# A change to a kernel

A Trainium2 kernel in raw Bass. Each change is traced through the code before it is run; then its result is given, and at the end why.

## The inputs

From the reference program:

~~~python
D_MODEL = 1024
BATCH = 1
SEQ = 256
DEPTH = 2
N_MIXERS = 4
F32 = jnp.float32
ROPE_THETA = 10000.0
DEEPNORM_ALPHA = (2.0 * DEPTH) ** 0.25
DEEPNORM_BETA = (8.0 * DEPTH) ** -0.25
LN_EPS = 1e-5
NEG_INF = -1e30
D_FF = ((8 * D_MODEL + 3 * 256 - 1) // (3 * 256)) * 256
RWKV_HEAD_DIM = 64
RWKV_HEADS = D_MODEL // RWKV_HEAD_DIM
RWKV_LORA_DECAY = 64
RWKV_LORA_ICLR = 64
RWKV_LORA_GATE = 128
RWKV_GN_EPS = 64e-5
GDN_HEAD_DIM = 128
GDN_HEADS = D_MODEL // GDN_HEAD_DIM
GDN_CONV = 4
GDN_CHUNK = 64
GDN_QKV = 3 * GDN_HEADS * GDN_HEAD_DIM
GDN_PROJ = 4 * GDN_HEADS * GDN_HEAD_DIM + 2 * GDN_HEADS
DIFF_HEADS = 8
DIFF_HEAD_DIM = D_MODEL // (2 * DIFF_HEADS)
ATTN_Q_BLOCK = 128
SWA_HEAD_DIM = 64
SWA_Q_HEADS = D_MODEL // SWA_HEAD_DIM
SWA_KV_HEADS = SWA_Q_HEADS // 8
SWA_WINDOW = 128
SWA_QKV = (SWA_Q_HEADS + 2 * SWA_KV_HEADS) * SWA_HEAD_DIM
N_META = 16
BLOCK = 128
SSD_HEADS = 8
SSD_HEAD_DIM = 64
SSD_D = SSD_HEADS * SSD_HEAD_DIM
SSD_GROUPS = 2
SSD_STATE = 64
def setup_inputs(seed=0):
    out = dict(first_inputs(seed))
    for name, value in second_inputs(seed + 1).items():
        if name != "x":
            out[name + "_2"] = value
    return out
def setup_inputs(seed=0):
    import zlib
    import numpy as np
    out = dict(_drawn_inputs(seed))
    spreads = {}
    factors = {'rwkv_w1': 8.0,
     'rwkv_w2': 8.0,
     'rwkv_a0': 5.752,
     'rwkv_k_k': 4.178,
     'rwkv_gn_g': 8.0,
     'rwkv_gn_b': 8.0,
     'gdn_norm_g': 8.0,
     'conv_b_2': 6.205,
     'd_skip_2': 8.0,
     'ssd_norm_g_2': 7.804,
     'fox_f_b_2': 27.984,
     'mla_q_norm_g_2': 8.0,
     'mla_kv_norm_g_2': 8.0}
    for name, (base, spread) in spreads.items():
        noise = np.random.default_rng([zlib.crc32(name.encode()), seed]).standard_normal(out[name].shape)
        drawn = base * np.exp(spread * noise) if base else spread * noise
        out[name] = jnp.asarray(drawn.astype(out[name].dtype))
    for name, factor in factors.items():
        out[name] = (out[name] * factor).astype(out[name].dtype)
    return out
~~~

## The kernel

This version passes the check below. Parts that the changes do not touch are left out, as marked.

~~~python
from contextlib import ExitStack
import numpy as np
import concourse.bass as bass
from concourse import mybir
ALU = mybir.AluOpType
ACT = mybir.ActivationFunctionType
F32 = mybir.dt.float32
F32R = mybir.dt.float32r
AX_X = mybir.AxisListType.X
P = 128
D = 1024
DT = D // P
SEQ = 256
META = 16
TALL = META + SEQ
# ... lines 16 to 25 left out
DECAY_SCALE = float(np.exp(-0.5))
BANKS = 8
PIECES = [(0, 1), (0, 0)] + [(0, q) for q in range(2, 6)] + [(1, q) for q in range(6)]
FIRST = 2
# ... lines 30 to 95 left out
    cols, at = {}, 0
    def add(name, n):
        nonlocal at
        cols[name] = at
# ... lines 100 to 127 left out
    parts, cols, at = [], {}, 0
# ... lines 129 to 133 left out
        cols[name] = at
# ... lines 135 to 181 left out
        self.sent, self.taken, self.last = {}, {}, None
    def sig(self, sem):
        self.sent[sem] = self.sent.get(sem, 0) + 1
        self.last = (sem, self.sent[sem])
        return sem
    def nth(self, sem, n=1):
        self.taken[sem] = self.taken.get(sem, 0) + n
        return self.taken[sem]
def first_and_second_block(nc, stream, ada, params, consts, xin, cin, meta, out):
# ... lines 191 to 193 left out
    PC = param_columns()
    CC, _ = constants()
    nv, na, ng = nc.vector, nc.scalar, nc.gpsimd
    with ExitStack() as ctx:
        def sb(name, shape):
            return ctx.enter_context(nc.sbuf_tensor(name, shape, F32))
        def sem(name):
            return ctx.enter_context(nc.semaphore(name))
# ... lines 202 to 212 left out
        arena = over("arena", [P, SLOTS, DT, TALL], F32, arena_at)
# ... lines 214 to 217 left out
        par = sb("par", [P, PC["_n"]])
# ... lines 219 to 225 left out
        small = sb("small", [P, 3, TALL])
        silu_t = sb("silu_t", [P, 2, TALL])
        XX = sb("XX", [P, 4, 2, P])
        ZZ = sb("ZZ", [P, 4, P])
        TOK = sb("TOK", [P, 2, 3, P])
        AZ = sb("AZ", [P, 2, 2, P])
        PP = sb("PP", [P, 4, P])
        cols = sb("cols", [P, 64])
# ... lines 234 to 236 left out
        WL = sb("WL", [P, DT, 4])[:, :, :]
        bank = [ctx.enter_context(nc.psum_tensor(f"bank{b}", [P, 512], F32)) for b in range(BANKS)]
        slab_loaded = [sem(f"slab_loaded{s}") for s in range(RING)]
        slab_used = sem("slab_used")
        inputs_loaded, cond_loaded, consts_loaded = sem("inputs_loaded"), sem("cond_loaded"), sem("consts_loaded")
        ada_loaded = [sem(f"ada_loaded{n}") for n in range(HIGHS)]
        ada_used, first_piece, later_piece = sem("ada_used"), sem("first_piece"), sem("later_piece")
# ... lines 244 to 250 left out
        vstep, astep, pool_step = sem("vector_step"), sem("scalar_step"), sem("pool_step")
        full = {r: [sem(f"bank{b}_full_for_{r}") for b in range(BANKS)] for r in ("vector", "scalar")}
        full_for_vector, full_for_scalar = full["vector"], full["scalar"]
        free = {r: [sem(f"bank{b}_free_by_{r}") for b in range(BANKS)] for r in ("vector", "scalar")}
# ... lines 255 to 264 left out
        lerp_ready, lerp_used = sem("lerp_ready"), sem("lerp_used")
        v2p, a2p = sem("vector_result_for_tensor"), sem("scalar_result_for_tensor")
        v2a, a2v = sem("vector_result_for_scalar"), sem("scalar_result_for_vector")
        p2v = sem("tensor_done_for_vector")
        masks_loaded, late_loaded = sem("compact_masks_loaded"), sem("late_constants_loaded")
# ... lines 270 to 275 stand in the diff
        inverse_step = [sem(f"inverse_step{g}") for g in range(2)]
        sides_ready, solved_ready = sem("solve_sides_ready"), sem("solved_ready")
        state_ready = sem("chunk_state_ready")
        conds_ready, rows_ready = sem("spread_cond_ready"), sem("piece_rows_ready")
        chunk_added = sem("chunk_added")
# ... lines 281 to 292 left out
        def slot(i):
            return arena[:, i]
        def tl(i, j, T=SEQ, t0=0):
            return arena[:, i, j, t0:t0 + T]
        def pc(name, j=0, rows=P, width=1):
            return par[0:rows, PC[name] + j:PC[name] + j + width]
        def cm(name, w=P, off=0, rows=P, r0=0):
            return con[r0:rows, CC[name] + off:CC[name] + off + w]
        ident = cm("ident")
# ... lines 302 to 319 left out
        PKT = XX[:, :, :, :].rearrange("p a b f -> p (a b f)")[:, 0:864].rearrange("p (n f) -> p n f", n=2)
# ... lines 321 to 330 left out
        def mask64(name, w=64):
            return masks[:, CC[name] - CC["_n"]:CC[name] - CC["_n"] + w]
        GRAM = flat(3, 0, 2048).rearrange("p (g e c s f) -> p g e c s f", g=2, e=2, c=2, s=2)
        XR = XX.rearrange("p a b f -> p (a b f)").rearrange("p (g e c x f) -> p g e c x f", g=2, e=2, c=2, x=2)
        ZR = ZZ.rearrange("p a f -> p (a f)").rearrange("p (g u f) -> p g u f", g=2, u=4)
        late = con[:, CC["_late"]:CC["_n"]]
        CONDS = silu_t.rearrange("p a t -> p (a t)")[:, 0:32 * DT].rearrange("p (k m) -> p k m", k=DT)
        HALF = AZ.rearrange("p a b f -> p a (b f)")
# ... lines 339 to 346 left out
        LRAW = flat(8, 1536, 2048).rearrange("p (g u f) -> p g u f", g=2, u=4)
        EE = spare[:, 0:8 * 432].rearrange("p (h f) -> p h f", h=8)
        ebeta = WL.rearrange("p a b -> p (a b)")[:, 0:16]
        TOKENS = (TOK, late[:, 0:768].rearrange("p (c n f) -> p c n f", c=2, n=3))
# ... lines 351 to 356 stand in the diff
            return slice(P * tau + 64 * cc, P * tau + 64 * cc + 64)
        def half_rows(h):
            return slice(64 * h, 64 * h + 64)
        def xview(T):
# ... lines 361 to 364 left out
        def _(sp):
# ... lines 366 to 377 left out
            for dst, src in ((par[:, :], params), (arena[:, XAS, :, META:TALL], xin), (arena[:, US, :, 0:META], meta)):
                sp.dma_start(dst, src).then_inc(inputs_loaded, 16)
            for a in range(HIGHS, FIRST * PIECE_SLABS):
                ada_slab(a)
            slab(0)
            sp.dma_start(con[:, 0:CC["_late"]], consts[:, 0:CC["_late"]]).then_inc(consts_loaded, 16)
            sp.dma_start(masks, consts[:, CC["_n"]:CC["_all"]]).then_inc(masks_loaded, 16)
            for s in range(1, RING):
                slab(s)
            for s in range(RING, PROJ_SLABS + RING):
                slab(s)
                if s - RING < PROJECTION_PIECES * PIECE_SLABS:
                    ada_slab(FIRST * PIECE_SLABS + s - RING)
# ... lines 391 to 402 left out
        def _(eng):
# ... lines 404 to 406 left out
            def freed(b):
                r = prev[b] or "vector"
                n = pe.nth(free[r][b], 1 if prev[b] else 0)
                prev[b] = None
                return free[r][b], n
            def mm(o, l, r, start=True, stop_=True, hold=False):
                ins = nc.tensor.matmul(o, l, r, start=start, stop=stop_, skip_group_check=True)
                if owed and not hold:
                    ins.then_inc(owed.pop(0), 1)
                return ins
            def transpose_to(o, x, rows=P, hold=False):
                ins = nc.tensor.transpose(o, x, con[0:rows, CC["ident"]:CC["ident"] + rows])
# ... lines 419 to 421 left out
            def closing(b, reader):
                prev[b] = reader
                return full[reader][b]
# ... lines 425 to 488 left out
            def project(name, layer, n_tiles, k_tiles, rhs, T, banks, reader, n0=0, ready=None, final=False, freed_by=None):
                for n in range(n_tiles):
                    b = banks[n % len(banks)]
                    eng.wait_ge(*freed(b))
                    for k in range(k_tiles):
                        if n == 0 and ready is not None:
                            eng.wait_ge(ready, pe.nth(ready))
                        m = mm(bank[b][:, 0:T], w((name, layer, n0 + n, k)), rhs(k), k == 0,
                               k == k_tiles - 1, hold=k == k_tiles - 1)
                        if k == k_tiles - 1:
                            m.then_inc(closing(b, reader), 1)
                    prev[b] = freed_by or reader
                if final:
                    prev[b] = None
# ... lines 503 to 582 left out
            def row_sums(src_slot, b, reader, sel, width, wait=None):
                eng.wait_ge(*freed(b))
                for j in range(DT):
                    m = mm(bank[b][0:width, 0:SEQ], cm(sel, width, width * j), tl(src_slot, j), j == 0,
                           j == 7, hold=j == 7)
                    if j == 7:
                        m.then_inc(told(b, reader), 1)
            def spread(rows, sel, nrows, banks, close=closing):
                for j in range(DT):
                    b = banks[j // 2]
                    if j % 2 == 0:
                        eng.wait_ge(*freed(b))
                    m = mm(bank[b][:, 256 * (j % 2):256 * (j % 2) + SEQ], cm(sel, P, P * j, nrows), rows,
                           True, True, hold=j % 2)
                    if j % 2:
                        m.then_inc(close(b, "vector"), 1)
            def sum_piece(n, b, ready):
                eng.wait_ge(ready, pe.nth(ready))
                eng.wait_ge(*freed(b))
                for f in range(DT):
                    m = mm(bank[b][:, f:f + 1], acc[:, n % 2, P * f:P * f + P], one[:, :], True, True, hold=f == 7)
                    if f == 7:
                        m.then_inc(piece_summed, 1)
                prev[b] = "vector"
# ... lines 607 to 620 left out
            def sum_rows(n):
                eng.wait_ge(rows_ready, pe.nth(rows_ready))
                eng.wait_ge(*freed(7))
                for f in range(DT):
                    m = mm(bank[7][:, f:f + 1], acc[:, n % 2, P * (f % 4):P * (f % 4) + P], cm("own_half", 1, f // 4), True,
# ... lines 626 to 629 left out
            for n in range(FIRST):
                sum_piece(n, n, first_piece)
            U = lambda k: tl(US, k, SEQ, META)
            L = [lambda k: tl(2, k), lambda k: tl(3, k)]
            B4 = [0, 1, 2, 3]
            project("rwkv_k", 0, 8, 8, L[0], SEQ, B4, "scalar", ready=lerp_ready)
# ... lines 636 to 638 left out
            for k in range(8):
                wk = w(("w1a1", 0, 0, k))
                eng.wait_ge(lerp_ready, pe.nth(lerp_ready))
                m = mm(bank[4][0:64, 0:SEQ], wk[:, 0:64], L[1](k), k == 0, k == 7, hold=k == 7)
# ... lines 643 to 645 left out
            eng.wait_ge(lerp_ready, pe.nth(lerp_ready, 8))
            for k in range(8):
                wk = ring[:, ((at[0] - 8 + k) // BLOCKS) % RING, (at[0] - 8 + k) % BLOCKS, :]
                m = mm(bank[5][64:128, 0:SEQ], wk[:, 64:128], L[0](k), k == 0, k == 7, hold=k == 7)
# ... lines 650 to 652 left out
            eng.wait_ge(a2p, pe.nth(a2p, 2))
            for n in range(8):
                wk = w(("w2a2", 0, n, 0))
                b = 2 * (n % 2)
                eng.wait_ge(*freed(b))
# ... lines 658 to 664 stand in the diff
            owed.append(lerp_used)
            project("g1", 0, 1, 8, L[1], SEQ, [4], "scalar", ready=lerp_ready, final=True)
            eng.wait_ge(a2p, pe.nth(a2p))
# ... lines 668 to 685 stand in the diff
                    mm(bank[g][:, 256 + 64 * u:256 + 64 * u + 64], ident, mask64("ident64"), True, True)
            def turn_tokens(g, j):
                for tau in range(2):
                    b = 4 + tau
                    eng.wait_ge(*freed(b))
                    for n, s in enumerate((8, 4, 6, 5)):
                        m = transpose_to(bank[b][:, P * n:P * n + P], arena[:, s, j, P * tau:P * tau + P], hold=n == 3)
                        if n == 3:
                            m.then_inc(closing(b, "scalar"), 1)
            def grams(g, j):
# ... lines 696 to 698 left out
                for tau in range(2):
                    for src in range(2):
                        for cc in range(2):
                            for e in range(2):
# ... lines 703 to 706 left out
                                if last:
                                    m.then_inc(closing(banks[e], "vector"), 1)
            def turn_unit(g):
                eng.wait_ge(unit_ready[g], pe.nth(unit_ready[g]))
                for u in range(4):
                    for cc in range(2):
                        rows = half_rows(cc)
                        last = u == 3 and cc
                        m = mm(bank[g][rows, 64 * u:64 * u + 64], XR[rows, g, u // 2, u % 2, 1], ident[rows, rows], True,
# ... lines 716 to 772 left out
            def chunk_results(g):
# ... lines 774 to 777 left out
                four = [(e, cc) for cc in range(2) for e in range(2)]
                for tau in range(2):
# ... lines 780 to 782 left out
                    for e, cc in four:
                        mm(to(e, cc, o), S_[half_rows(cc), tau, e, 0:64], gram(e, cc, 0), True, True)
                    for e, cc in four:
                        mm(to(e, cc, o + 64), S_[half_rows(cc), tau, e, 64:P], gram(e, cc, 0), True, False)
                    for e, cc in four:
# ... lines 788 to 792 left out
                    states = [(e, cc) for e, cc in four if 2 * tau + cc < 3]
# ... lines 794 to 801 left out
                            last = tau and e
                            m = mm(to(e, cc, 320 + o), S_[half_rows(cc), tau, e, 0:64],
                                   T_[half_rows(cc), tau, 2, half_rows(e)], True, True, hold=last)
                            if last:
                                m.then_inc(full["vector"][CHUNK_BANKS[g][0]], 1)
# ... lines 807 to 813 stand in the diff
                for g in range(2):
                    turn_tokens(g, 2 * i + g)
                slab = PIECE_SLABS * (FIRST + PROJECTION_PIECES + 1 + i)
                for g in range(2):
# ... lines 818 to 825 left out
                sum_rows(FIRST + PROJECTION_PIECES + 1 + i)
# ... lines 827 to 834 left out
            def bonus_spread(q, b):
                eng.wait_ge(*freed(b))
                for e in range(2):
                    m = mm(bank[b][:, SEQ * e:SEQ * e + SEQ], cm("hselT", P, P * (2 * q + e)), small[:, 1, 0:SEQ],
                           True, True, hold=e)
                m.then_inc(closing(b, "vector"), 1)
            def less_mean(q):
                eng.wait_ge(v2p, pe.nth(v2p))
                for e in range(2):
                    m = mm(bank[q][:, SEQ * e:SEQ * e + SEQ], mask64("less_head_mean", P), tl(5, 2 * q + e), True, True, hold=e)
                m.then_inc(told(q, "scalar"), 1)
                prev[q] = "vector"
            def variance(q):
# ... lines 848 to 852 left out
                m.then_inc(closing(b, "scalar"), 1)
            prev[4] = None
            for c in (1, 2):
# ... lines 856 to 858 left out
                for j in range(DT):
                    for e in range(2):
# ... lines 861 to 864 left out
                        if last:
                            m.then_inc(closing(c, "vector"), 1)
# ... lines 867 to 871 left out
            for j in range(DT):
                b = B4[j % 4]
                eng.wait_ge(*freed(b))
                if j >= 4:
                    eng.wait_ge(v2p, pe.nth(v2p))
# ... lines 877 to 1227 left out
        def _(eng):
            a = Counts()
            act = na.activation
            def inverse_root(to, x, signal, scale=1.0):
                act(x, x, ACT.Ln, scale=scale).then_inc(a.sig(astep), 1)
                eng.wait_ge(*a.last)
                act(to, x, ACT.Exp, scale=-0.5).then_inc(a.sig(signal), 1)
# ... lines 1235 to 1258 left out
            def scaled(a_slab):
                at = a_slab % HIGHS
                eng.wait_ge(ada_loaded[at], 16 * (a_slab // HIGHS + 1))
                for half in range(2):
# ... lines 1263 to 1267 left out
                    act(to, ada_ring[:, at, half], ACT.Copy, scale=cond[:, k:k + 1]).then_inc(a.sig(ada_scaled), 1)
            def piece_rows(n):
                eng.wait_ge(ada_used, PIECE_SLABS * (n + 1))
                eng.wait_ge(piece_summed, n - 1)
                act(acc[:, n % 2, 0:512], bank[6][:, :], ACT.Copy).then_inc(a.sig(rows_ready), 1)
            def norm_out(n, T, signal=input_high_ready):
                t0 = xview(T)
                for j in range(DT):
                    eng.wait_ge(normed, a.nth(normed))
                    if n < len(STAGES):
                        act(input_high(STAGES[n], j, T), tl(9, j, T), ACT.Identity, bias=lnc[:, n, 1, j:j + 1],
                            scale=lnc[:, n, 0, j:j + 1]).then_inc(a.sig(signal), 1)
                        continue
                    act(tl(US, j, T, t0), tl(9, j, T), ACT.Identity, bias=lnc[:, n, 1, j:j + 1],
                             scale=lnc[:, n, 0, j:j + 1]).then_inc(a.sig(signal), 1)
            def ffn(n, T):
# ... lines 1284 to 1286 left out
                for f in range(FT):
                    eng.wait_ge(gate_full, a.nth(gate_full))
                    two_halves = f >= 2 and T == SEQ
                    if two_halves:
                        act(HALF[:, 0], bank[2 * (f % 3)][:, 0:T], ACT.Copy).then_inc(a.sig(half_out), 1)
# ... lines 1292 to 1296 left out
                    if two_halves:
                        eng.wait_ge(up_full, full_up)
                        act(HALF[:, 1], bank[2 * (f % 3) + 1][:, 0:T], ACT.Copy).then_inc(a.sig(half_out), 1)
# ... lines 1300 to 1308 left out
            def copies(n_tiles, banks, dst, func=ACT.Copy, T=SEQ, last=None, **kw):
                for n in range(n_tiles):
                    b = banks[n % len(banks)]
                    eng.wait_ge(full_for_scalar[b], a.nth(full_for_scalar[b]))
# ... lines 1313 to 1316 left out
            B4 = [0, 1, 2, 3]
            copies(8, B4, lambda n: tl(4, n))
            eng.wait_ge(full_for_scalar[4], a.nth(full_for_scalar[4]))
            act(small[0:64, 0, 0:SEQ], bank[4][0:64, 0:SEQ], ACT.Tanh).then_inc(a.sig(a2p), 1)
            eng.wait_ge(full_for_scalar[5], a.nth(full_for_scalar[5]))
            act(small[64:128, 0, 0:SEQ], bank[5][64:128, 0:SEQ], ACT.Copy).then_inc(a.sig(a2p), 1)
            for n in range(8):
                for half, dst in ((0, 5), (1, 6)):
# ... lines 1325 to 1335 stand in the diff
                act(tl(8, n), bank[b][:, 0:SEQ], ACT.Copy).then_inc(a.sig(free["scalar"][b]), 1)
                if n % 2:
                    scaled((FIRST + 2) * PIECE_SLABS + n // 2)
# ... lines 1339 to 1356 stand in the diff
                    for tau in range(2):
                        b = 4 + tau
                        eng.wait_ge(full_for_scalar[b], a.nth(full_for_scalar[b]))
                        act(TOKENS[g][:, tau], bank[b][:, 0:384].rearrange("p (n f) -> p n f", n=3), ACT.Copy).then_inc(a.sig(astep), 1)
                        act(SIDES[g][:, tau, :, 0:64], bank[b][:, 384:512].rearrange("p (n f) -> p n f", n=2), ACT.Copy).then_inc(a.sig(free["scalar"][b]), 1)
# ... lines 1362 to 1367 stand in the diff
                        b = FACTOR_BANKS[g][tau]
                        eng.wait_ge(full_for_scalar[b], a.nth(full_for_scalar[b]))
                        act(SIDES[g][:, tau, :, 64:P], bank[b][:, 0:P].rearrange("p (n f) -> p n f", n=2), ACT.Copy).then_inc(a.sig(sides_ready), 1)
                for g in range(2):
                    for tau in range(2):
                        b = FACTOR_BANKS[g][tau]
                        eng.wait_ge(full_for_scalar[b], a.nth(full_for_scalar[b]))
                        act(SOLVED[g][:, tau], bank[b][:, 0:256].rearrange("p (n f) -> p n f", n=2), ACT.Copy).then_inc(a.sig(solved_ready), 1)
                for g in range(2):
                    for cc in (1, 0):
# ... lines 1378 to 1380 left out
                        act(halves(5), bank[b][:, 0:256].rearrange("p (c q f) -> p c q f", c=2, q=2)[:, :, 1], ACT.Copy).then_inc(a.sig(astep), 1)
                        if cc:
                            act(tl(2, j)[:, 64:P], bank[b][:, 256:320], ACT.Copy).then_inc(a.sig(free["scalar"][b]), 1)
                        else:
                            act(halves(2), bank[b][:, 256:512].rearrange("p (c h f) -> p c h f", c=2, h=2)[:, :, 0], ACT.Copy).then_inc(a.sig(a2v if j == DT - 1 else free["scalar"][b]), 1)
            piece_rows(len(PIECES) - 2)
            na.preload_act_table_set("natural_log_exp_and_others")
            heads = lambda q: arena[:, 3, 2 * q:2 * q + 2, 0:SEQ]
            in_bank = lambda b: bank[b][:, :].rearrange("p (n f) -> p n f", n=2)
            for q in range(4):
                eng.wait_ge(full_for_scalar[q], a.nth(full_for_scalar[q]))
                act(heads(q), in_bank(q), ACT.Square).then_inc(a.sig(head_squared), 1)
            for q in range(4):
                b = 4 + q % 2
                eng.wait_ge(full_for_scalar[b], a.nth(full_for_scalar[b]))
                act(heads(q), in_bank(b), ACT.Ln, bias=cols[:, 60:61]).then_inc(a.sig(free["scalar"][b]), 1)
                eng.wait_ge(*a.last)
                act(heads(q), heads(q), ACT.Exp, scale=-0.5).then_inc(a.sig(head_scaled), 1)
# ... lines 1399 to 1404 left out
            eng.wait_ge(v2a, a.nth(v2a))
            def soft(r, T, alog):
                act(rows8(2, T, r), rows8(1, T, r), ACT.Abs).then_inc(a.sig(astep), 1)
                eng.wait_ge(*a.last)
                act(cols[0:r, 48:49], pc(alog, rows=r), ACT.Exp).then_inc(a.sig(astep), 1)
                act(rows8(2, T, r), rows8(2, T, r), ACT.Exp, scale=-1.0).then_inc(a.sig(a2v), 1)
            for n in range(24):
                b = n % 4
                if n == 3:
                    eng.wait_ge(full_for_scalar[4], a.nth(full_for_scalar[4]))
                    act(rows8(0), bank[4][0:8, 0:SEQ], ACT.Sigmoid).then_inc(a.sig(astep), 1)
                    eng.wait_ge(full_for_scalar[5], a.nth(full_for_scalar[5]))
                    act(rows8(1), bank[5][0:8, 0:SEQ], ACT.Identity, bias=pc("gdn_dtb", rows=8)).then_inc(a.sig(astep), 1)
                    eng.wait_ge(*a.last)
                    soft(8, SEQ, "gdn_alog")
                eng.wait_ge(v2a, a.nth(v2a))
                act(tl((2, 4, 5)[n // 8], n % 8), XX[:, b].rearrange("p a f -> p (a f)"), ACT.Silu).then_inc(a.sig(free["scalar"][b]), 1)
# ... lines 1422 to 1424 left out
            for c in range(4):
                t = slice(64 * c, 64 * c + 64)
                act(rows8(5)[:, t], rows8(4)[:, t], ACT.Exp, scale=-1.0,
                    bias=rows8(4)[:, 64 * c + 63:64 * c + 64]).then_inc(a.sig(a2p if c == 3 else astep), 1)
            eng.wait_ge(*a.last)
            act(slot(8)[:, :, 0:SEQ], slot(2)[:, :, 0:SEQ], ACT.Square).then_inc(a.sig(head_squared), 1)
# ... lines 1431 to 1452 left out
            for p in range(2):
# ... lines 1454 to 1465 left out
                for hb in range(4):
# ... lines 1467 to 1472 left out
                    for tau in range(2):
                        act(DTOK[:, 0, hb, tau], bank[b][:, 256 + P * tau:256 + P * tau + P], ACT.Copy,
                            scale=cols[:, 8 * tau + h:8 * tau + h + 1]).then_inc(a.sig(free["scalar"][b] if tau else astep), 1)
# ... lines 1476 to 1600 left out
        def _(eng):
# ... lines 1602 to 1718 left out
            def modulation(n, b):
# ... lines 1720 to 1722 left out
                nv.tensor_tensor(mods[:, i, at], bank[b][:, 0:DT], pc(f"ada_b{i}", 8 * q, width=DT), ALU.add).then_inc(v.sig(free["vector"][b]), 1)
# ... lines 1724 to 1759 left out
            for n in range(FIRST):
# ... lines 1761 to 1767 left out
            nv.tensor_tensor(slot(9)[:, :, 1:SEQ], u[:, :, 0:SEQ - 1], u[:, :, 1:SEQ], ALU.subtract).then_inc(v.sig(vstep), 1)
            nv.tensor_scalar(slot(9)[:, :, 0:1], u[:, :, 0:1], -1.0, None, ALU.mult).then_inc(v.sig(vstep), 1)
            eng.wait_ge(*v.last)
            def lerp(i, s):
                for j in range(DT):
                    nv.scalar_tensor_tensor(out=tl(s, j), in0=tl(9, j), scalar=pc("mu", 8 * i + j),
                                                 in1=tl(US, j, SEQ, META), op0=ALU.mult, op1=ALU.add).then_inc(v.sig(lerp_ready), 1)
# ... lines 1775 to 1777 left out
            nv.tensor_scalar(x, x, ALPHA, None, ALU.mult).then_inc(v.sig(vstep), 1)
            nv.tensor_scalar(arena[:, XAS, :, 0:META], arena[:, US, :, 0:META], ALPHA, None, ALU.mult).then_inc(v.sig(base_ready), 1)
            eng.wait_ge(lerp_used, v.nth(lerp_used))
            lerp(4, 2)
            eng.wait_ge(lerp_used, v.nth(lerp_used))
# ... lines 1783 to 1800 stand in the diff
            nv.tensor_tensor(S(4), S(4), S(3), ALU.mult).then_inc(v.sig(vstep), 1)
            eng.wait_ge(*v.last)
# ... lines 1803 to 1834 stand in the diff
                return ap.unsqueeze(1).to_broadcast([P, 4, w])
            def masked(g):
                for e in range(2):
                    b = GRAM_BANKS[g][e]
                    eng.wait_ge(full_for_vector[b], v.nth(full_for_vector[b]))
                    gram = bank[b][:, :].rearrange("p (n f) -> p n f", n=4)
                    nv.tensor_tensor(GRAM[:, g, e].rearrange("p c s f -> p (c s) f"), gram,
                                     four_units(mask64("before64", P), P), ALU.mult).then_inc(v.sig(vstep), 1)
                    nv.tensor_tensor(XR[:, g, e, :, 1], gram[:, 0:4:2, 0:64], over_tiles(mask64("first64"), 2, 64),
# ... lines 1844 to 1848 left out
            def middle(g, l):
                eng.wait_ge(full_for_vector[g], v.nth(full_for_vector[g]))
                nv.tensor_tensor(ZR[:, g], bank[g][:, 0:256].rearrange("p (u f) -> p u f", u=4),
                                 four_units(mask64(f"merge64_{l}"), 64), ALU.mult).then_inc(v.sig(middle_ready[g]), 1)
            def merged(g, l):
                eng.wait_ge(full_for_vector[2 + g], v.nth(full_for_vector[2 + g]))
# ... lines 1855 to 1858 left out
            def chunk_results(g, j):
                for cc in (1, 0):
                    b = CHUNK_BANKS[g][cc]
                    eng.wait_ge(full_for_vector[b], v.nth(full_for_vector[b]))
                    got = bank[b][:, 0:256].rearrange("p (c q f) -> p c q f", c=2, q=2)
                    mine = tl(7, j).rearrange("p (c h f) -> p c h f", c=2, h=2)[:, :, cc]
                    for tau in range(2):
                        c = 2 * tau + cc
                        if c in (1, 2):
                            nv.tensor_tensor(tl(9, j)[:, 64 * (c - 1):64 * c], bank[b][:, 320 + P * tau:384 + P * tau],
                                             mask64("ident64"), ALU.add).then_inc(v.sig(vstep), 1)
                    nv.tensor_tensor(mine, mine, got[:, :, 0], ALU.add).then_inc(v.sig(chunk_added), 1)
            modulation(FIRST + PROJECTION_PIECES, 7)
            for i in range(DT // 2):
                for g in range(2):
                    masked(g)
                for l in range(1, 6):
                    for g in range(2):
# ... lines 1877 to 1882 stand in the diff
            eng.wait_ge(*v.last)
            nv.memset(cols[:, 63:64], 0.0).then_inc(v.sig(scratch_done), 1)
            nv.tensor_tensor(HEAD_MEAN, ident, mask64("less_head_mean", P), ALU.subtract).then_inc(v.sig(vstep), 1)
            eng.wait_ge(a2v, v.nth(a2v))
            H = lambda c: arena[:, 2, :, 64 * c:64 * c + 64]
            wl = lambda c: WL[:, :, c:c + 1].to_broadcast([P, DT, 64])
            for c in range(3):
                if c:
                    eng.wait_ge(full_for_vector[c], v.nth(full_for_vector[c]))
# ... lines 1892 to 1894 left out
            for q, b in ((0, 4), (1, 5), (2, 7), (3, 3)):
                eng.wait_ge(full_for_vector[b], v.nth(full_for_vector[b]))
                nv.tensor_tensor(two(8, q), two(8, q), pair(b), ALU.mult).then_inc(v.sig(free["vector"][b]), 1)
            for j in range(DT):
                b = j % 4
                eng.wait_ge(full_for_vector[b], v.nth(full_for_vector[b]))
                nv.tensor_tensor(tl(5, j)[:, 64:256], tl(5, j)[:, 64:256], bank[b][:, 64:256], ALU.add).then_inc(v.sig(v2p), 1)
            gate = lambda j: tl(US, j, SEQ, META)
            eng.wait_ge(free["vector"][3], v.sent[free["vector"][3]])
            for j in range(DT):
                nv.scalar_tensor_tensor(out=tl(8, j), in0=tl(8, j), scalar=pc("gn_b", j), in1=gate(j),
                                        op0=ALU.add, op1=ALU.mult).then_inc(v.sig(vstep), 1)
            for q in range(4):
                eng.wait_ge(head_squared, v.nth(head_squared))
                for e in range(2):
                    j = 2 * q + e
                    nv.scalar_tensor_tensor(out=tl(5, j), in0=bank[q][:, SEQ * e:SEQ * e + SEQ], scalar=pc("gn_g", j), in1=gate(j),
# ... lines 1912 to 1914 left out
            for q in range(5):
                if q < 4:
                    eng.wait_ge(*gated)
                    eng.wait_ge(head_scaled, v.nth(head_scaled))
                    nv.tensor_tensor(two(5, q), two(5, q), two(3, q), ALU.mult).then_inc(v.sig(vstep), 1)
                    scaled[q] = v.last
                if q:
                    eng.wait_ge(*scaled[q - 1])
                    nv.tensor_tensor(two(5, q - 1), two(5, q - 1), two(8, q - 1), ALU.add).then_inc(v.sig(v2p), 1)
# ... lines 1924 to 1927 left out
            for n, l, q in ((0, 0, 3), (1, 1, 0), (2, 1, 3)):
                g, b = gain_and_bias(n)
                shift, scale = mods[:, l, 8 * q:8 * q + 8], mod1[:, l, 8 * q + 8:8 * q + 16]
                nv.tensor_tensor(lnc[:, n, 0], g, scale, ALU.mult).then_inc(v.sig(vstep), 1)
                nv.tensor_tensor(lnc[:, n, 1], b, scale, ALU.mult).then_inc(v.sig(vstep), 1)
# ... lines 1933 to 1939 left out
            def softplus(r, T):
                R = lambda n: arena[0:r, 9, n, 0:T]
                eng.wait_ge(a2v, v.nth(a2v))
# ... lines 1943 to 2320 left out
    cols = param_columns()
# ... lines 2322 to 2374 left out
~~~

## The check

Each version is built for the chip and then run in the instruction-level simulator with its race detector on. The run must end, and the outputs must be finite and agree with the reference within bounds. A version can fail by a data race, a semaphore race, a deadlock, NaN or inf, wrong values, a read of memory that it has not written, or a refusal by the build. The simulator fills memory that was never written with NaN and refuses most reads of bytes that still belong to an earlier tile. The race detector takes semaphore waits and drains, with what follows from them, as order. Queue order serves between TensorE's matmuls and transposes, except in the row-tile case below; on another engine it does not order a compute instruction's write after an earlier compute instruction's read, whatever the distance. It also counts as data races, when nothing orders them, two engines on one PSUM bank and 32-partition quadrant, reads included; two matmuls from different row tiles of one tiling mode into one bank and quadrant; and two Pool instructions in which different Q7 cores both read or both write the same 16 partitions, the cores being counted from each operand's start partition. A wait on an engine's compute instruction covers its earlier compute instructions. Most reads of SBUF or PSUM bytes last written under another tensor's name are refused, padding included.

## Change 1, to the kernel above

~~~diff
--- before.py
+++ after.py
@@ -270,6 +270,7 @@
         scratch_done = sem("late_region_free")
         head_squared, head_scaled = sem("head_squares_ready"), sem("head_scales_ready")
         delta_gates = sem("delta_gates_ready")
+        key_squared, key_scaled, key_normed = sem("key_squares_ready"), sem("key_scales_ready"), sem("keys_normed")
         unit_ready = [sem(f"unit_triangle_ready{g}") for g in range(2)]
         turned_ready = [sem(f"turned_ready{g}") for g in range(2)]
         middle_ready = [sem(f"middle_factor_ready{g}") for g in range(2)]
@@ -351,6 +352,12 @@
         SIDES = (AZ, late[:, 768:1280].rearrange("p (c e f) -> p c e f", c=2, e=2))
         SOLVED = (PP.rearrange("p (c e) f -> p c e f", c=2), late[:, 1280:1792].rearrange("p (c e f) -> p c e f", c=2, e=2))
         HEAD_MEAN = PP[:, 0]
+        token_flat = TOK.rearrange("p a b f -> p (a b f)")
+        KEY_MEAN = token_flat[:, 512:640]
+        KEY_TEMP = (token_flat[:, 0:512].rearrange("p (n f) -> p n f", n=2), PP.rearrange("p (n c) f -> p n (c f)", n=2))
+        KEYS = (XX[:, 0:2].rearrange("p n c f -> p n (c f)"), XX[:, 2:4].rearrange("p n c f -> p n (c f)"),
+                ZZ.rearrange("p (n c) f -> p n (c f)", n=2), AZ.rearrange("p n c f -> p n (c f)"))
+        FIRST_KEYS = XX.rearrange("p n c f -> p n (c f)")
         FACTOR_BANKS = ((4, 5), (2, 3))
         CHUNK_BANKS = ((6, 7), (4, 5))
         def tokens_of(tau, cc):
@@ -658,7 +665,19 @@
                 mm(bank[b][:, 0:SEQ], wk[0:64, :], small[0:64, 0, 0:SEQ], True, True, hold=True).then_inc(closing(b, "scalar"), 1)
                 eng.wait_ge(*freed(b + 1))
                 mm(bank[b + 1][:, 0:SEQ], wk[64:128, :], small[64:128, 0, 0:SEQ], True, True, hold=True).then_inc(closing(b + 1, "scalar"), 1)
-            project("rwkv_r", 0, 8, 8, L[1], SEQ, B4, "scalar", ready=lerp_ready)
+            def key_means(q):
+                b = (5, 7)[q % 2]
+                eng.wait_ge(key_squared, q + 1)
+                eng.wait_ge(*freed(b))
+                for e in range(2):
+                    m = mm(bank[b][:, SEQ * e:SEQ * e + SEQ], KEY_MEAN, KEY_TEMP[q % 2][:, e], True, True, hold=e)
+                m.then_inc(closing(b, "scalar"), 1)
+            for n in range(8):
+                project("rwkv_r", 0, 1, 8, L[1], SEQ, [n % 4], "scalar", n0=n, ready=None if n else lerp_ready)
+                if n in (2, 3):
+                    key_means(n - 2)
+                if n in (5, 6):
+                    key_means(n - 3)
             owed.append(lerp_used)
             sum_piece(FIRST, 6, later_piece)
             project("rwkv_v", 0, 8, 8, L[0], SEQ, B4, "scalar", ready=lerp_ready)
@@ -668,18 +687,15 @@
             project("g2", 0, 8, 1, lambda k: small[:, 1, 0:SEQ], SEQ, B4, "scalar", final=True)
             left(PROJ_SLABS)
             eng.wait_ge(consts_loaded, 16)
-            eng.wait_ge(a2p, pe.nth(a2p))
-            row_sums(9, 4, "vector", "hsel", 16)
+            sum_piece(FIRST + 1, 7, later_piece)
+            sum_piece(FIRST + 2, 6, later_piece)
             eng.wait_ge(v2p, pe.nth(v2p))
             row_sums(3, 5, "scalar", "hsel", 16)
-            eng.wait_ge(a2p, pe.nth(a2p))
-            spread(small[:, 2, 0:SEQ], "hselT", P, B4)
-            sum_piece(FIRST + 1, 7, later_piece)
-            sum_piece(FIRST + 2, 6, later_piece)
             for q in range(PIECE_SLABS):
                 stream_slab(PIECE_SLABS * (FIRST + PROJECTION_PIECES) + q)
             sum_rows(FIRST + PROJECTION_PIECES)
             eng.wait_ge(masks_loaded, 16)
+            eng.wait_ge(a2p, pe.nth(a2p))
             for g in range(2):
                 eng.wait_ge(*freed(g))
                 for u in range(4):
@@ -807,7 +823,7 @@
                 for b in CHUNK_BANKS[g]:
                     prev[b] = "scalar"
             for i in range(DT // 2):
-                if i == 0:
+                if i in (0, 2):
                     eng.wait_ge(v2p, pe.nth(v2p))
                 for g in range(2):
                     grams(g, 2 * i + g)
@@ -1325,11 +1341,33 @@
                     b = 2 * (n % 2) + half
                     eng.wait_ge(full_for_scalar[b], a.nth(full_for_scalar[b]))
                     act(tl(dst, n), bank[b][:, 0:SEQ], ACT.Sigmoid, bias=pc("a0" if half else "w0", n)).then_inc(a.sig(free["scalar"][b]), 1)
+            def key_square(q):
+                if q > 1:
+                    eng.wait_ge(key_normed, q - 1)
+                act(KEY_TEMP[q % 2], KEYS[q], ACT.Square).then_inc(a.sig(key_squared), 1)
+            def key_scale(q):
+                b, x = (5, 7)[q % 2], KEY_TEMP[q % 2]
+                eng.wait_ge(full_for_scalar[b], a.nth(full_for_scalar[b]))
+                act(x, bank[b][:, :].rearrange("p (n f) -> p n f", n=2), ACT.Ln, scale=64.0,
+                    bias=cols[:, 61:62]).then_inc(a.sig(free["scalar"][b]), 1)
+                eng.wait_ge(*a.last)
+                act(x, x, ACT.Exp, scale=-0.5).then_inc(a.sig(key_scaled), 1)
+            na.preload_act_table_set("natural_log_exp_and_others")
+            eng.wait_ge(v2a, a.nth(v2a))
+            key_square(0)
+            key_square(1)
             for n in range(8):
                 b = B4[n % 4]
                 eng.wait_ge(full_for_scalar[b], a.nth(full_for_scalar[b]))
                 act(tl(7, n), bank[b][:, 0:SEQ], ACT.Copy).then_inc(a.sig(free["scalar"][b]), 1)
                 scaled(FIRST * PIECE_SLABS + n)
+                if n in (2, 3):
+                    key_scale(n - 2)
+                if n == 4:
+                    key_square(2)
+                    key_square(3)
+                if n in (5, 6):
+                    key_scale(n - 3)
             for n in range(8):
                 b = B4[n % 4]
                 eng.wait_ge(full_for_scalar[b], a.nth(full_for_scalar[b]))
@@ -1339,18 +1377,17 @@
             eng.wait_ge(full_for_scalar[4], a.nth(full_for_scalar[4]))
             act(small[:, 1, 0:SEQ], bank[4][:, 0:SEQ], ACT.Sigmoid).then_inc(a.sig(a2p), 1)
             copies(8, B4, lambda n: tl(US, n, SEQ, META), last=a2v)
-            eng.wait_ge(consts_loaded, 16)
-            eng.wait_ge(v2a, a.nth(v2a))
-            act(slot(9)[:, :, 0:SEQ], slot(2)[:, :, 0:SEQ], ACT.Square).then_inc(a.sig(a2p), 1)
-            eng.wait_ge(v2a, a.nth(v2a))
-            inverse_root(small[0:16, 2, 0:SEQ], small[0:16, 2, 0:SEQ], a2p)
             eng.wait_ge(full_for_scalar[5], a.nth(full_for_scalar[5]))
-            act(small[0:16, 1, 0:SEQ], bank[5][0:16, 0:SEQ], ACT.Copy).then_inc(a.sig(astep), 1)
-            eng.wait_ge(v2a, a.nth(v2a))
-            act(slot(3)[:, :, 0:SEQ], slot(9)[:, :, 0:SEQ], ACT.Exp, scale=-DECAY_SCALE).then_inc(a.sig(a2v), 1)
-            eng.wait_ge(v2a, a.nth(v2a))
-            act(slot(5)[:, :, 0:SEQ], slot(5)[:, :, 0:SEQ], ACT.Exp, scale=-DECAY_SCALE).then_inc(a.sig(a2v), 1)
-            act(slot(9)[:, :, 0:SEQ], slot(9)[:, :, 0:SEQ], ACT.Exp, scale=DECAY_SCALE).then_inc(a.sig(a2v), 1)
+            act(small[0:16, 1, 0:SEQ], bank[5][0:16, 0:SEQ], ACT.Copy).then_inc(a.sig(a2p), 1)
+            def decay_powers(h):
+                x = lambda i: arena[:, i, 4 * h:4 * h + 4, 0:SEQ]
+                eng.wait_ge(v2a, a.nth(v2a))
+                act(x(3), x(9), ACT.Exp, scale=-DECAY_SCALE).then_inc(a.sig(a2v), 1)
+                if h == 0:
+                    eng.wait_ge(v2a, a.nth(v2a))
+                act(x(5), x(5), ACT.Exp, scale=-DECAY_SCALE).then_inc(a.sig(a2v), 1)
+                act(x(9), x(9), ACT.Exp, scale=DECAY_SCALE).then_inc(a.sig(a2v), 1)
+            decay_powers(0)
             piece_rows(FIRST + PROJECTION_PIECES)
             for i in range(DT // 2):
                 for g in range(2):
@@ -1362,6 +1399,8 @@
                 for g in range(2):
                     eng.wait_ge(full_for_scalar[g], a.nth(full_for_scalar[g]))
                     act(XR[:, g, :, :, 0], bank[g][:, 0:256].rearrange("p (e c f) -> p e c f", e=2, c=2), ACT.Copy).then_inc(a.sig(turned_ready[g]), 1)
+                if i == 0:
+                    decay_powers(1)
                 piece_rows(FIRST + PROJECTION_PIECES + 1 + i)
                 for g in range(2):
                     for tau in range(2):
@@ -1783,18 +1822,23 @@
             lerp(0, 3)
             eng.wait_ge(lerp_used, v.nth(lerp_used))
             lerp(2, 2)
+            nv.tensor_scalar(cols[:, 8:16], par[:, PC["k_a"]:PC["k_a"] + 8], -1.0, 1.0, ALU.mult, ALU.add).then_inc(v.sig(vstep), 1)
+            eng.wait_ge(consts_loaded, 16)
+            eng.wait_ge(masks_loaded, 16)
+            nv.tensor_tensor(KEY_MEAN, ident, mask64("less_head_mean", P), ALU.subtract).then_inc(v.sig(vstep), 1)
+            eng.wait_ge(a2p, 1)
+            for j in range(DT):
+                nv.tensor_scalar(KEYS[j // 2][:, j % 2], tl(4, j), pc("k_k", j), None, ALU.mult).then_inc(v.sig(v2a if j == 7 else vstep), 1)
+            eng.wait_ge(*v.last)
+            for q in range(2):
+                eng.wait_ge(key_scaled, q + 1)
+                nv.tensor_tensor(KEYS[q], KEYS[q], KEY_TEMP[q], ALU.mult).then_inc(v.sig(key_normed), 1)
             modulation(FIRST, 6)
             eng.wait_ge(lerp_used, v.nth(lerp_used))
             lerp(5, 3)
-            nv.tensor_scalar(cols[:, 8:16], par[:, PC["k_a"]:PC["k_a"] + 8], -1.0, 1.0, ALU.mult, ALU.add).then_inc(v.sig(vstep), 1)
-            eng.wait_ge(*v.last)
-            eng.wait_ge(consts_loaded, 16)
             eng.wait_ge(a2v, v.nth(a2v))
             S = lambda i: slot(i)[:, :, 0:SEQ]
-            nv.memset(small[:, :, :], 0.0).then_inc(v.sig(vstep), 1)
-            eng.wait_ge(*v.last)
-            for j in range(DT):
-                nv.tensor_scalar(tl(2, j), tl(4, j), pc("k_k", j), None, ALU.mult).then_inc(v.sig(v2a if j == 7 else vstep), 1)
+            nv.memset(small[:, 1, :], 0.0).then_inc(v.sig(vstep), 1)
             for j in range(DT):
                 nv.tensor_scalar(tl(3, j), tl(6, j), pc("k_a", j), cols[:, 8 + j:9 + j], ALU.mult, ALU.add).then_inc(v.sig(vstep), 1)
             eng.wait_ge(*v.last)
@@ -1803,32 +1847,46 @@
             for j in range(DT):
                 nv.scalar_tensor_tensor(out=tl(3, j), in0=tl(7, j), scalar=pc("r_k", j), in1=tl(4, j),
                                              op0=ALU.mult, op1=ALU.mult).then_inc(v.sig(v2p if j == 7 else vstep), 1)
-            eng.wait_ge(full_for_vector[4], v.nth(full_for_vector[4]))
-            nv.tensor_scalar(small[0:16, 2, 0:SEQ], bank[4][0:16, 0:SEQ], 1.0, 1e-6, ALU.mult, ALU.add).then_inc(v.sig(v2a), 1)
             def two(s, q, T=SEQ):
                 return arena[:, s, 2 * q:2 * q + 2, 0:T]
             def pair(b, w_=512):
                 return bank[b][:, 0:w_].rearrange("p (n f) -> p n f", n=2)
-            for j in range(DT):
-                nv.tensor_tensor_scan(tl(9, j), cm("reset64", SEQ), tl(5, j), 0.0, ALU.mult, ALU.add).then_inc(v.sig(v2a if j == 7 else vstep), 1)
-            for q in range(4):
-                eng.wait_ge(full_for_vector[q], v.nth(full_for_vector[q]))
-                nv.tensor_tensor(two(2, q), two(2, q), pair(q), ALU.mult).then_inc(v.sig(free["vector"][q]), 1)
-            products = v.last
+            def four(i, h):
+                return arena[:, i, 4 * h:4 * h + 4, 0:SEQ]
+            def log_decay(j):
+                signal = v2a if j == 3 else vstep
+                nv.tensor_tensor_scan(tl(9, j), cm("reset64", SEQ), tl(5, j), 0.0, ALU.mult, ALU.add).then_inc(v.sig(signal), 1)
+            def log_decay_until(h):
+                eng.wait_ge(*v.last)
+                nv.tensor_tensor(four(5, h), four(9, h), four(5, h), ALU.subtract).then_inc(v.sig(v2a), 1)
+            def decayed_reads(h):
+                eng.wait_ge(a2v, v.nth(a2v))
+                nv.tensor_tensor(four(7, h), four(7, h), four(3, h), ALU.mult).then_inc(v.sig(vstep), 1)
+                nv.tensor_copy(WL[:, 4 * h:4 * h + 4], arena[:, 3, 4 * h:4 * h + 4, 63:SEQ:64]).then_inc(v.sig(vstep), 1)
+            def decayed_keys(h, keys):
+                eng.wait_ge(a2v, v.nth(a2v))
+                nv.scalar_tensor_tensor(out=four(5, h), in0=keys, scalar=-1.0, in1=four(5, h), op0=ALU.mult, op1=ALU.mult).then_inc(v.sig(vstep), 1)
+            def learned_keys(h, keys):
+                nv.tensor_tensor(four(2, h), keys, four(6, h), ALU.mult).then_inc(v.sig(vstep), 1)
+            def grown_learned_keys(h):
+                eng.wait_ge(*v.last)
+                eng.wait_ge(a2v, v.nth(a2v))
+                nv.tensor_tensor(four(6, h), four(2, h), four(9, h), ALU.mult).then_inc(v.sig(vstep), 1)
+            def grown_keys(h):
+                nv.tensor_tensor(four(4, h), four(4, h), four(9, h), ALU.mult).then_inc(v.sig(v2p), 1)
+            for q in (2, 3):
+                eng.wait_ge(key_scaled, q + 1)
+                nv.tensor_tensor(two(2, q), KEYS[q], KEY_TEMP[q % 2], ALU.mult).then_inc(v.sig(vstep), 1)
+            for j in range(4):
+                log_decay(j)
+            log_decay_until(0)
+            learned_keys(0, FIRST_KEYS)
             modulation(FIRST + 1, 7)
             modulation(FIRST + 2, 6)
-            eng.wait_ge(*products)
-            nv.tensor_tensor(S(5), S(9), S(5), ALU.subtract).then_inc(v.sig(v2a), 1)
-            eng.wait_ge(a2v, v.nth(a2v))
-            nv.tensor_tensor(S(7), S(7), S(3), ALU.mult).then_inc(v.sig(vstep), 1)
-            nv.tensor_copy(WL, slot(3)[:, :, 63:SEQ:64]).then_inc(v.sig(vstep), 1)
-            eng.wait_ge(a2v, v.nth(a2v))
-            nv.scalar_tensor_tensor(out=S(5), in0=S(2), scalar=-1.0, in1=S(5), op0=ALU.mult, op1=ALU.mult).then_inc(v.sig(vstep), 1)
-            nv.tensor_tensor(S(2), S(2), S(6), ALU.mult).then_inc(v.sig(vstep), 1)
-            eng.wait_ge(*v.last)
-            eng.wait_ge(a2v, v.nth(a2v))
-            nv.tensor_tensor(S(6), S(2), S(9), ALU.mult).then_inc(v.sig(vstep), 1)
-            nv.tensor_tensor(S(4), S(4), S(9), ALU.mult).then_inc(v.sig(v2p), 1)
+            decayed_reads(0)
+            decayed_keys(0, FIRST_KEYS)
+            grown_learned_keys(0)
+            grown_keys(0)
             eng.wait_ge(*v.last)
             eng.wait_ge(masks_loaded, 16)
             def four_units(ap, w):
@@ -1877,6 +1935,21 @@
                         middle(g, l)
                     for g in range(2):
                         merged(g, l)
+                    if i == 0 and l in (1, 2):
+                        log_decay(2 * l + 2)
+                        log_decay(2 * l + 3)
+                    if i == 0 and l == 3:
+                        log_decay_until(1)
+                    if i == 1 and l == 1:
+                        decayed_reads(1)
+                    if i == 1 and l == 2:
+                        decayed_keys(1, four(2, 1))
+                    if i == 1 and l == 3:
+                        learned_keys(1, four(2, 1))
+                    if i == 1 and l == 4:
+                        grown_learned_keys(1)
+                    if i == 1 and l == 5:
+                        grown_keys(1)
                 modulation(FIRST + PROJECTION_PIECES + 1 + i, 7)
                 for g in range(2):
                     chunk_results(g, 2 * i + g)
~~~

### Trace

1. Diff inventory, in order.
 - Semaphores `key_squared`, `key_scaled`, `key_normed` are added.
 - Views are added on existing tensors: `KEY_MEAN` and `KEY_TEMP[0]` in TOK, `KEY_TEMP[1]` in PP, `KEYS` in XX, ZZ, AZ.
 - PE: `key_means` on banks 5 and 7 is woven into the eight `rwkv_r` tiles. The old `row_sums(9,4)` and `spread` go, two `sum_piece` calls move up, and an `a2p` wait moves down.
 - PE: the `v2p` wait is now at i = 0 and 2.
 - ACT: `key_square` and `key_scale` are added, with Ln bias `cols[:, 61:62]`. The decay exponentials are split into `decay_powers(0)` before the pair loop and `decay_powers(1)` inside i = 0.
 - DVE: keys are built early, the memset shrinks to `small[:, 1]`, and decay products run by halves, the second half inside i = 0 and i = 1.

2. Views. TOK has 2*3*128 = 768 columns; temp takes 0:512 and mean 512:640. PP has 512, and XX has 1024, so `FIRST_KEYS` is [P,4,256]. ZZ and AZ have 512 each. All fit, and every read goes through the tensor that wrote it.

3. Does `wait_ge(a2p, 1)` cover slot 4? ACT issues `copies(8, B4, tl(4, n))` before the Tanh that raises `a2p`. A wait on the Tanh covers the copies, so it does. KEY_MEAN waits for both `consts_loaded` and `masks_loaded`.

4. Key pipeline. Squares 0 and 1 follow `v2a`. `key_means(0)` follows tile 2 on bank 5, and `key_scale(0)` takes that bank at n = 2. q=1 uses bank 7 at n = 3. `key_square(2)` at n = 4 waits `key_normed` 1, which DVE sends after `key_scaled` 1. `key_means(2)` at n = 5 waits `key_squared` 3 and the free of bank 5. No cycle: DVE needs only ACT up to n = 3 before its two products. `KEY_TEMP[0]` is rewritten only after PE read it (the full wait) and DVE read it (`key_normed`). Mean times 64 gives the sum of squares, so the scale is right. Who writes `cols[:, 61:62]` stands in left-out lines.

5. `rwkv_r` calls: `lerp_ready` is passed only for n = 0, so eight waits are taken, as before. Banks n % 4 chain through `closing` and `freed`. `hold=e` keeps the last matmul of `key_means` clear for its own increment.

6. Do the freed banks still hold up? After g2, banks 0..2 have prev "scalar", and bank 3 is None through `final`. Bank 3's last copy raises `a2v`, DVE waits for it before the `v2p` that PE waits on. Bank 5's copy now raises `a2p` 4, which PE waits for before the pair loop. Closed by those waits.

7. Counts. `v2a`: keys 1, `log_decay(3)` 2, until(0) 3, until(1) 4. ACT waits 1, 2, 3, 4. `a2v`: g2 gives 1, half 0 gives 2-4, half 1 gives 5-7. DVE takes the same numbers in the same order. `v2p`: `grown_keys(0)` serves i = 0, and `grown_keys(1)`, at i = 1 and l = 5, serves i = 2. `small[:, 1]` is zeroed before the `v2p` that leads to bank 5's row sums, so its zeros precede ACT's copy. Counts agree.

8. Same-engine write after read: `decayed_keys(1)` reads `four(2, 1)` at l = 2, and `learned_keys(1)` writes it at l = 3. `middle(g, 3)` signals PE after that read, and `merged(g, 3)` waits for PE's answer, so the read is covered.

9. Can ACT block in `decay_powers(1)`? It needs `v2a` 4, sent after l = 3 of i = 0. The turned copies precede it on ACT, and the printed merge waits of DVE are on PE banks. No printed line closes a cycle.

10. Which memory do the late halves live in? `decay_powers(1)` writes `x(3)`, that is `arena[:, 3, 4:8, 0:SEQ]`. With TALL = 272 these tiles start at columns 1088, 1360, 1632 and 1904 of slot 3 and end at 2160. But `GRAM = flat(3, 0, 2048)` with 2*2*2*2*128 = 2048 columns. The body of `flat` is left out; the arguments read as slot, start, end: `LRAW = flat(8, 1536, 2048)` splits into 2*4*64 = 512. Slot 3 was dead before the old loop, as its last reads, `S(7)*S(3)` and the WL copy, came first. That agrees with GRAM being laid over it. GRAM for g = 1 is then columns 1024..2047.

11. i = 0 by hand. `masked(1)` writes GRAM g = 1. After l = 3 ACT writes exponentials over columns 1088 and up, while GRAM's pair is still needed: `chunk_results(g)` on PE reads `gram(e, cc, 0)` later. Nearly all of tile j = 1's masked Gram blocks are replaced by decay factors.

12. i = 1. DVE runs `masked(0)` and `masked(1)`, rewriting 0..2047. Then at l = 1 `decayed_reads(1)` computes `four(7, 1) * four(3, 1)` and copies WL from column 63 of those tiles. It reads Gram entries, not exponentials, for tiles 4 to 6 and most of 7. `a2v` orders it after ACT's write but does not preserve the bytes.

13. Is it a race first? ACT's write follows `v2a` 4, hence the DVE masking. PE's `sum_rows` waits `rows_ready`, which `piece_rows` raises after `decay_powers(1)` on ACT; PE work after it, such as `chunk_results`, is ordered. PE reads of GRAM between l = 3 and `sum_rows` would be unordered, but those lines are left out. Factor banks (2, 3) for g = 1 are also the merge banks `2 + g`, so that work belongs after the merges. A race is possible but not shown.

14. Forecast: semaphores and banks hold, while slot 3 carries two live tenants through i = 0 and i = 1. The overwritten data is finite (decays at most 1, Gram products), so the outputs should come out finite and wrong. A race report from an unseen Gram read is the second possibility.

Verdict before the run: it gives wrong values (chance of passing: 13 in 100).

### Result

The version failed with a data race.

~~~text
RaceCondition: Single-core race (core 0)
WRITE(arena_53) without proper synchronization with prior op READ(arena_53) which is PE instruction #559, but this WRITE is only synchronized with PE instructions through #544.
Prior Instruction I-1431 :  PE Matmult out=[dt.float32@bank1_set+64:[[512, 64], [1, 64]]] in=[dt.float32@XX_set+640:[[1024, 64], [1, 64]], dt.float32@arena_53_set+7808:[[21760, 64], [1, 64]]] start_tensor_calc=True stop_tensor_calc=True tile_size=(64, 64) tile_position=(0, 0) 
Current Instruction I-16687 : ACT Activation wait:S[vector_result_for_scalar]>=4 out=[dt.float32@arena_53_set+7616:[[21760, 128], [272, 4], [1, 256]]] in=[dt.float32@arena_53_set+20672:[[21760, 128], [272, 4], [1, 256]], 0, -0.6065306597126334, 0] func=ActivationFunctionType.Exp  update:S[scalar_result_for_vector]++1
~~~

## Trying a fix

Steps 10 to 13 found this: arena column 7616 is slot 3 (6528) plus 1088, where `x(3)` of `decay_powers(1)` starts; PE instruction #559 read `GRAM` at 7808, inside that write. Its g = 1 blocks are live, so those exponentials need another home, not just a wait.

~~~diff
--- before.py
+++ after.py
@@ -1389,4 +1389,13 @@
                 act(x(9), x(9), ACT.Exp, scale=DECAY_SCALE).then_inc(a.sig(a2v), 1)
             decay_powers(0)
+            def later_powers(i):
+                x = lambda n: arena[:, n, 4:8, 0:SEQ]
+                eng.wait_ge(v2a, a.nth(v2a))
+                if i == 0:
+                    act(x(5), x(5), ACT.Exp, scale=-DECAY_SCALE).then_inc(a.sig(a2v), 1)
+                    return
+                act(x(2), x(9), ACT.Exp, scale=-DECAY_SCALE).then_inc(a.sig(a2v), 1)
+                eng.wait_ge(*a.last)
+                act(x(9), x(9), ACT.Exp, scale=DECAY_SCALE).then_inc(a.sig(a2v), 1)
             piece_rows(FIRST + PROJECTION_PIECES)
             for i in range(DT // 2):
@@ -1400,6 +1409,6 @@
                     eng.wait_ge(full_for_scalar[g], a.nth(full_for_scalar[g]))
                     act(XR[:, g, :, :, 0], bank[g][:, 0:256].rearrange("p (e c f) -> p e c f", e=2, c=2), ACT.Copy).then_inc(a.sig(turned_ready[g]), 1)
-                if i == 0:
-                    decay_powers(1)
+                if i < 2:
+                    later_powers(i)
                 piece_rows(FIRST + PROJECTION_PIECES + 1 + i)
                 for g in range(2):
@@ -1860,17 +1869,17 @@
                 eng.wait_ge(*v.last)
                 nv.tensor_tensor(four(5, h), four(9, h), four(5, h), ALU.subtract).then_inc(v.sig(v2a), 1)
-            def decayed_reads(h):
+            def decayed_reads(h, s):
                 eng.wait_ge(a2v, v.nth(a2v))
-                nv.tensor_tensor(four(7, h), four(7, h), four(3, h), ALU.mult).then_inc(v.sig(vstep), 1)
-                nv.tensor_copy(WL[:, 4 * h:4 * h + 4], arena[:, 3, 4 * h:4 * h + 4, 63:SEQ:64]).then_inc(v.sig(vstep), 1)
+                nv.tensor_tensor(four(7, h), four(7, h), four(s, h), ALU.mult).then_inc(v.sig(vstep), 1)
+                nv.tensor_copy(WL[:, 4 * h:4 * h + 4], arena[:, s, 4 * h:4 * h + 4, 63:SEQ:64]).then_inc(v.sig(vstep), 1)
             def decayed_keys(h, keys):
                 eng.wait_ge(a2v, v.nth(a2v))
                 nv.scalar_tensor_tensor(out=four(5, h), in0=keys, scalar=-1.0, in1=four(5, h), op0=ALU.mult, op1=ALU.mult).then_inc(v.sig(vstep), 1)
-            def learned_keys(h, keys):
-                nv.tensor_tensor(four(2, h), keys, four(6, h), ALU.mult).then_inc(v.sig(vstep), 1)
-            def grown_learned_keys(h):
+            def learned_keys(h, keys, s, signal):
+                nv.tensor_tensor(four(s, h), keys, four(6, h), ALU.mult).then_inc(v.sig(signal), 1)
+            def grown_learned_keys(h, s):
                 eng.wait_ge(*v.last)
                 eng.wait_ge(a2v, v.nth(a2v))
-                nv.tensor_tensor(four(6, h), four(2, h), four(9, h), ALU.mult).then_inc(v.sig(vstep), 1)
+                nv.tensor_tensor(four(6, h), four(s, h), four(9, h), ALU.mult).then_inc(v.sig(vstep), 1)
             def grown_keys(h):
                 nv.tensor_tensor(four(4, h), four(4, h), four(9, h), ALU.mult).then_inc(v.sig(v2p), 1)
@@ -1881,10 +1890,10 @@
                 log_decay(j)
             log_decay_until(0)
-            learned_keys(0, FIRST_KEYS)
+            learned_keys(0, FIRST_KEYS, 2, vstep)
             modulation(FIRST + 1, 7)
             modulation(FIRST + 2, 6)
-            decayed_reads(0)
+            decayed_reads(0, 3)
             decayed_keys(0, FIRST_KEYS)
-            grown_learned_keys(0)
+            grown_learned_keys(0, 2)
             grown_keys(0)
             eng.wait_ge(*v.last)
@@ -1941,12 +1950,12 @@
                     if i == 0 and l == 3:
                         log_decay_until(1)
+                    if i == 0 and l == 4:
+                        decayed_keys(1, four(2, 1))
+                    if i == 0 and l == 5:
+                        learned_keys(1, four(2, 1), 6, v2a)
                     if i == 1 and l == 1:
-                        decayed_reads(1)
-                    if i == 1 and l == 2:
-                        decayed_keys(1, four(2, 1))
-                    if i == 1 and l == 3:
-                        learned_keys(1, four(2, 1))
+                        decayed_reads(1, 2)
                     if i == 1 and l == 4:
-                        grown_learned_keys(1)
+                        grown_learned_keys(1, 6)
                     if i == 1 and l == 5:
                         grown_keys(1)
~~~

The late half no longer touches slot 3. Both uses of `four(2, 1)` end before the fifth `v2a`; only then are exponentials written there. `a2v` 5, 6 and 7 match `decayed_keys(1)`, `decayed_reads(1)` and `grown_learned_keys(1, 6)`. The risks are a left-out read of slot 2's learned keys, a cycle through left-out PE order, and the bias in `cols[:, 61:62]`, whose writer is not printed. A pass is more likely than not. Chance of passing: 77 in 100.

The patched version passed the check.

The run confirms the new home for the late exponentials: no race, no cycle, and values within bounds; the patched version was not run on a chip. The patch cures the fault and keeps the halves. It gives up the overlap of two late exponentials with i = 0, and an extra `v2a` hand-over is added. The wait before `x(9)` is unproven alone; `decay_powers(0)`, the other place, still lacks one.

## Why change 1 failed

The rule comes from the check: a write must be ordered after another engine's earlier reads of the same bytes, and an awaited signal orders only what came before it. The signal that ACT awaits, `v2a` 4, leaves merge levels l = 4 and l = 5 still due. The message places the PE read (#559) after the last PE instruction that it covers (#544). The PE merge lines are left out, so that the read belongs to one of these levels is inferred from its output, bank 1 from column 64, which is part of what `middle(1, l)` masks.

Before the change, slot 3's exponential and both its uses ended before the pair loop.

A chip would be harmed: the Trainium skill's architecture overview says engines run in parallel and synchronise only through semaphores.

The trace in hindsight. Step 13 went wrong in its weighing. It rightly said that PE reads of GRAM between l = 3 and `sum_rows` would be unordered. But the only readers it weighed by name were `chunk_results` and the factor work, and it concluded "A race is possible but not shown" without asking whether the merges read GRAM.

The printed loop `for l in range(1, 6)` calls `middle(g, l)`, which masks a PE product in `bank[g]` at every level. Two levels follow the `l == 3` signal, and ACT has no wait on them. The message shows a masked Gram block as an operand of a product into bank 1, and the race is reported before any wrong value. Step 14 therefore went wrong in saying that the semaphores hold and in putting the race report second.

Step 9 traced whether `decay_powers(1)` could block, not what PE did meanwhile. No step checked ACT against itself either: the `x(9)` write follows the `x(3)` read of `x(9)` with no wait on ACT between them that covers that read. The message does not name this pair. The patched version waits there for the late half, but `decay_powers(0)` still has the pair and the run reported nothing, so it is not shown to be a fault.

To carry over. When a write is moved into a loop whose scratch lies over the same slot, list every engine's reads of that scratch still due after the awaited signal, including later merge levels. An overlay that destroys live data may have an unordered reader too, and a wait that only lets the write land before a later read does not save the data.
